# A change to a kernel

A Trainium2 kernel in Tile. Each change is traced through the code before it is run; then its result is given, and at the end why.

## The inputs

From the reference program:

~~~python
D_MODEL = 1024
BATCH = 1
SEQ = 256
DEPTH = 2
CHUNK = 64
GLA_HEADS = 4
GLA_DK = 64
GLA_DV = 128
GLA_RANK = 16
GLA_TAU = 16.0
RET_HEADS = 4
RET_DK = 128
RET_DV = 128
ROPE_BASE = 10000.0
D_FF = 2816
N_EXPERTS = 8
TOP_K = 2
D_FF_EXPERT = 1408
EPS = 1e-6
GLA_QK = GLA_HEADS * GLA_DK
GLA_V = GLA_HEADS * GLA_DV
RET_QK = RET_HEADS * RET_DK
RET_V = RET_HEADS * RET_DV
MIX_WIDTH = GLA_V + RET_V
IN_SPLITS = (GLA_QK, GLA_QK, GLA_V, GLA_V, GLA_RANK, RET_QK, RET_QK, RET_V, RET_V)
IN_WIDTH = sum(IN_SPLITS)
N_DENSE = (DEPTH + 1) // 2
N_MOE = DEPTH // 2
F32 = jnp.float32
GRID_W = 64
CTX_LEN = 256
N_MIXERS = 2
N_A = (DEPTH + 1) // 2
N_B = DEPTH // 2
N_MOD = 9
CONV_DIM = D_MODEL
CONV_W = 3
MLA_HEADS = 8
QK_NOPE = 128
QK_ROPE = 64
QK_HEAD = QK_NOPE + QK_ROPE
V_HEAD = 128
Q_LORA = 256
KV_LORA = 128
QK_SCALE = QK_HEAD ** -0.5
Q_BLOCK = 128
_drawn_inputs = setup_inputs
def setup_inputs(seed=0):
    out = dict(first_inputs(seed))
    for name, value in second_inputs(seed + 1).items():
        if name != "x":
            out[name + "_2"] = value
    return out
def setup_inputs(seed=0):
    import zlib
    import numpy as np
    out = dict(_drawn_inputs(seed))
    spreads = {}
    factors = {'norm_mix_g': 3.217,
     'norm_ffn_g': 2.972,
     'gla_b_alpha': 4.737,
     'gla_norm_g': 8.0,
     'ret_gn_g': 4.397,
     'ret_gn_b': 4.259,
     'ctx_2': 4.111,
     'mla_g_qa_2': 8.0,
     'mla_g_kva_2': 6.75,
     'mla_g_q_2': 8.0,
     'mla_g_k_2': 8.0}
    for name, (base, spread) in spreads.items():
        noise = np.random.default_rng([zlib.crc32(name.encode()), seed]).standard_normal(out[name].shape)
        drawn = base * np.exp(spread * noise) if base else spread * noise
        out[name] = __import__('jax').numpy.asarray(drawn.astype(out[name].dtype))
    for name, factor in factors.items():
        out[name] = (out[name] * factor).astype(out[name].dtype)
    return out
~~~

## The kernel

This version passes the check below. Parts that the changes do not touch are left out, as marked.

~~~python
from contextlib import ExitStack
import numpy as np
import concourse.bass as bass
import concourse.tile as tile
from concourse import mybir
from concourse._compat import with_exitstack
F32 = mybir.dt.float32
F32R = mybir.dt.float32r
I32 = mybir.dt.int32
AF = mybir.ActivationFunctionType
OP = mybir.AluOpType
AX = mybir.AxisListType
D = 1024
KD = 8
TOK = 256
FF = 2816
FE = 1408
NE = 8
EPS = 1e-6
PI = 3.14159265358979323846
C_ID, C_U, C_MF, C_MB, C_LT, C_LS, C_IO, C_P, C_IF = 0, 128, 256, 384, 512, 576, 704, 832, 960
C_RES = 1024
C_ROPE = C_RES
C_DEC = C_ROPE + 512
C_ALL = C_DEC + 4 * 384
# ... lines 26 to 32 stand in the diff
        self.nraw, self.nsplit = nraw, nsplit
        self.units, self.steps, self.deferred, self.behind = [], [], [], []
    def step(self, units, fn, late=False, after=0):
        self.steps.append((len(self.units), len(units), fn, late))
        self.units += units
        self.behind += [after] * len(units)
    def later(self, n, fn):
        self.deferred.append([n, fn])
    def settle(self):
        while self.deferred:
            self.deferred.pop(0)[1]()
    def run(self):
        nc, U = self.nc, self.units
        order = [i for i, u in enumerate(U) if u[1]]
        rank = {u: r for r, u in enumerate(order)}
# ... lines 48 to 51 left out
        for i, u in enumerate(U):
            if self.behind[i]:
                held.append([i, self.behind[i]])
                continue
            seq.append(i)
# ... lines 57 to 61 left out
        def loads():
            while st["load"] < len(U):
# ... lines 64 to 67 left out
                src = U[i][0]
                a, b = src.shape[1], src.shape[2]
                t = self.raw.tile([128, 2048], F32, name="raw")
                v = t[:, :a * b].rearrange("p (a b) -> p a b", a=a)
                nc.sync.dma_start(v, src)
                raws[i] = v
                st["load"] += 1
        def prep(i):
# ... lines 76 to 82 left out
            if layout is not None:
# ... lines 84 to 88 left out
            for pick in (layout[1] if layout is not None else [None]):
                hd, ld, sv = (h, l, v) if pick is None else (pick[0](h), pick[0](l), pick[1](v))
                nc.scalar.copy(hd, sv)
# ... lines 92 to 109 left out
        for a, n, fn, late in self.steps:
# ... lines 111 to 117 left out
            for i in range(a, a + n):
                if U[i][1]:
                    got.append(parts.pop(i))
                else:
                    assert i in raws
                    got.append(raws.pop(i))
# ... lines 124 to 134 left out
            for d in list(self.deferred):
                d[0] -= 1
                if d[0] < 0 and d in self.deferred:
                    self.deferred.remove(d)
                    d[1]()
def kmajor(w, k0, k1, c0, c1):
    return w[k0 * 128:k1 * 128, c0:c1].rearrange("(k p) n -> p k n", p=128)
@with_exitstack
def body(ctx: ExitStack, tc: tile.TileContext, A: dict, out: bass.AP):
    nc = tc.nc
    ps_a = ctx.enter_context(tc.tile_pool(name="psa", bufs=5, space=bass.MemoryType.PSUM))
    ps_m = ctx.enter_context(tc.tile_pool(name="psm", bufs=1, space=bass.MemoryType.PSUM))
    ps_t = ctx.enter_context(tc.tile_pool(name="pst", bufs=2, space=bass.MemoryType.PSUM))
# ... lines 148 to 154 stand in the diff
    def bank():
        return ps_a.tile([128, 512], F32, name="acc")
    def tbank():
        return ps_t.tile([128, 512], F32, name="tb")
    def T():
        return tmp.tile([128, 512], F32, name="T")
    ident = cst.tile([128, 128], F32, name="ident")
    crow = tmp.tile([8, 128], F32, name="crow", bufs=1)
    nc.scalar.dma_start(crow, A["c"].rearrange("o (n p) -> (o n) p", p=128))
    nc.scalar.dma_start(ident, A["consts"][:, C_ID:C_ID + 128])
    def const(pool, a, b):
        t = pool.tile([128, b - a], F32, name=f"const{a}")
        nc.gpsimd.dma_start(t, A["consts"][:, a:b])
        return t
    ones = cst.tile([128, 128], F32, name="ones")
    nc.vector.memset(ones, 1.0)
    pos = tmp.tile([128, 2], I32, name="pos", bufs=1)
# ... lines 172 to 260 stand in the diff
    def act(units, fn, layout=None, late=False):
# ... lines 262 to 268 stand in the diff
    def do(fn):
        S.step([], fn)
    H = cst.tile([128, KD, 512], F32, name="H")
    accs = cst.tile([128, 512], F32, name="accs")
    def rsqrt_ops(ms, n):
        y = tmp.tile([128, 32], F32, name="rs", bufs=2)[:, :n]
        t = tmp.tile([128, 32], F32, name="rst", bufs=2)[:, :n]
        u = tmp.tile([128, 32], F32, name="rsu", bufs=2)[:, :n]
        V = nc.vector
        return y, [
            lambda: V.tensor_scalar(y.bitcast(I32), ms.bitcast(I32), 1, None, op0=OP.logical_shift_right),
            lambda: V.tensor_scalar(y.bitcast(I32), y.bitcast(I32), -1.0, float(0x5f3759df), op0=OP.mult, op1=OP.add),
            lambda: V.tensor_mul(t, y, y),
            lambda: V.tensor_mul(t, t, ms),
            lambda: V.scalar_tensor_tensor(u, t, -10.0 / 3.0, t, op0=OP.add, op1=OP.mult),
            lambda: V.scalar_tensor_tensor(y, u, 5.0, y, op0=OP.add, op1=OP.mult),
            lambda: V.scalar_tensor_tensor(t, y, 9.0 / 64.0, y, op0=OP.mult, op1=OP.mult),
            lambda: V.scalar_tensor_tensor(t, t, -0.1875, ms, op0=OP.mult, op1=OP.mult),
            lambda: V.scalar_tensor_tensor(y, t, 0.5625, y, op0=OP.add, op1=OP.mult),
# ... lines 288 to 293 left out
    def mean_sq(parts, scale):
        ms = tmp.tile([128, 32], F32, name="ms", bufs=2)
        k = 0
        for p in parts:
            n = p.shape[1]
            nc.vector.tensor_scalar(ms[:, k:k + n], p, scale, EPS, op0=OP.mult, op1=OP.add)
            k += n
        return rsqrt(ms[:, :k], k)
    def bcast(dst, cols):
        for i, c in enumerate(cols):
            nc.tensor.transpose(dst[:, i * 128:(i + 1) * 128], c, ident)
    class Stat:
        def __init__(self, off):
            self.off = off
            self.s = slice(off, off + TOK)
            self.pend = self.R = None
        def add(self, m):
            src = H[:, m, self.s]
            if m == 0:
                nc.scalar.activation(accs[:, self.s], src, AF.Square)
                return
            sq = T()[:, :TOK]
            nc.scalar.activation(sq, src, AF.Square)
            if self.pend is not None:
# ... lines 318 to 322 left out
        def mm(self):
            self.p = tbank()
            self.sums(self.p, 0, [accs[:, self.s], self.pend])
        def sums(self, p, b0, src):
            src = [x for x in src if x is not None]
            for j, t_ in enumerate(src):
                for t in range(2):
                    mm(p[:, blk(b0 + t)], t_[:, blk(t)], ones, start=(j == 0 and t == 0 and b0 == 0),
                       stop=(j == len(src) - 1), skip_group_check=True)
        def rs_ops(self):
            ms = tmp.tile([128, 32], F32, name="ms", bufs=2)
            self.r, ops = rsqrt_ops(ms[:, :2], 2)
            src = self.p.rearrange("p (t c) -> p t c", c=128)[:, :2, 0]
            return [lambda: nc.vector.tensor_scalar(ms[:, :2], src, 1.0 / D, EPS, op0=OP.mult, op1=OP.add)] + ops
# ... lines 337 to 339 left out
        def spread(self):
            self.R = tbank()
            bcast(self.R, [self.r[:, t:t + 1].to_broadcast([128, 128]) for t in range(2)])
        def done(self):
            pass
        def modulate(self, hi, lo, a, b):
            def finish(m, t):
                v = T()[:, :TOK]
                nc.scalar.activation(hi[:, m, self.s], t, AF.Identity, scale=a[:, m:m + 1], bias=b[:, m:m + 1])
                if m % 2 == 0:
                    nc.vector.tensor_scalar(v, t, a[:, m:m + 1], b[:, m:m + 1], op0=OP.mult, op1=OP.add)
                else:
                    nc.scalar.activation(v, t, AF.Identity, scale=a[:, m:m + 1], bias=b[:, m:m + 1])
                nc.vector.tensor_sub(lo[:, m, self.s], v, hi[:, m, self.s].bitcast(F32))
            ts = []
            for m in range(KD):
                t = T()[:, :TOK]
                nc.vector.tensor_mul(t, H[:, m, self.s], self.R[:, :TOK])
                ts.append(t)
                if m == 0:
                    finish(0, t)
                    yield 0
                elif m > 1:
                    finish(m - 1, ts[m - 1])
                    yield m - 1
            finish(KD - 1, ts[KD - 1])
            yield KD - 1
    class Final(Stat):
        def __init__(self):
            super().__init__(0)
            self.acc2 = cst.tile([128, TOK], F32, name="acc2")
            self.sq, self.n = [], 0
        def add(self, m):
            for scale in (1.0, vc("final_g", m)):
                sq = T()[:, :TOK]
                nc.scalar.activation(sq, H[:, m, self.s], AF.Square, scale=scale)
                self.sq.append(sq)
        def take(self):
            if self.n == 0 and self.sq:
                self.p = tbank()
            for i, sq in enumerate(self.sq):
                for t in range(2):
                    mm(self.p[:, blk(i % 2 * 2 + t)], sq[:, blk(t)], ones, start=(self.n == 0), stop=True,
                       skip_group_check=True)
                    self.n += 1
            self.sq = []
        def mm(self):
            self.take()
        def rs(self):
            v = self.p.rearrange("p (t c) -> p t c", c=128)[:, :, 0]
            ms = tmp.tile([128, 32], F32, name="ms", bufs=2)
            nc.vector.tensor_scalar(ms[:, 0:2], v[:, 0:2], 1.0 / D, EPS, op0=OP.mult, op1=OP.add)
            nc.vector.tensor_scalar(ms[:, 2:4], v[:, 2:4], 1.0 / D, None, op0=OP.mult)
            nc.vector.scalar_tensor_tensor(ms[:, 2:4], ms[:, 0:2], EPS, ms[:, 2:4], op0=OP.mult, op1=OP.add)
            self.r = rsqrt(ms[:, 0:4], 4)
        def spread(self):
            self.R = tbank()
            bcast(self.R, [self.r[:, i:i + 1].to_broadcast([128, 128]) for i in (2, 3, 0, 1)])
            nc.scalar.copy(self.acc2, self.R[:, TOK:])
        def modulate(self, hi, lo, a, b):
            ag = cst.tile([128, KD], F32, name="A_final")
            nc.vector.tensor_mul(ag, a, vc("final_g", 0, KD))
# ... lines 402 to 415 left out
        mm(o, whi, xhi, start=first, stop=False, skip_group_check=True)
        mm(o, whi, xlo, start=False, stop=False, skip_group_check=True)
        mm(o, wlo, xhi, start=False, stop=last, skip_group_check=True)
    def dot_x(o, xhi, xlo, whi, wlo, first, last):
        mm(o, xhi, whi, start=first, stop=False, skip_group_check=True)
        mm(o, xhi, wlo, start=False, stop=False, skip_group_check=True)
        mm(o, xlo, whi, start=False, stop=last, skip_group_check=True)
# ... lines 423 to 429 left out
    def out_proj(st, w, nk, T_, resid, k0=0, split=False, hook=None, between=None, kouter=False, late=False):
# ... lines 431 to 434 left out
        if True:
            for cg, gi in order:
# ... lines 437 to 439 left out
                def fn(part, cg=cg, gi=gi, ka=ka, kb=kb, hold=hold, sp=sp, last=(gi == len(kg) - 1)):
# ... lines 441 to 445 left out
                    def run(o, j, s, first):
                        for k in range(ka, kb):
                            dot_w(o, whi[:, k - ka, blk(j)], wlo[:, k - ka, blk(j)], ghi[:, k, s], glo[:, k, s],
                                  first=(k == 0 and first), last=(k == nk - 1))
# ... lines 450 to 477 left out
    def swiglu(st, T_, nff, w1, w3, w2, resid, entry, gp, hook=None):
# ... lines 479 to 488 left out
        for pt in range(nparts):
            f0 = pt * nh
            for c0 in range(f0, f0 + nh, 2):
# ... lines 492 to 495 left out
                if c0 == 0:
                    def fn(p1, p3, n=n):
                        st["g"] = gp()
                        nh_ = T_ // TOK
                        B = [[bank() for _ in range(2)] for _ in range(nh_)]
                        def mm_half(h, kcs):
                            for kc in kcs:
                                for i, (whi, wlo) in enumerate((p1, p3)):
                                    for j in range(n):
                                        dot_w(B[h][i][:, half(j)], whi[:, kc, blk(j)], wlo[:, kc, blk(j)],
                                              st["a"][0][:, kc, half(h)], st["a"][1][:, kc, half(h)],
                                              first=(kc == 0 and j == 0), last=(kc == KD - 1))
                        entry(mm_half, lambda h: evac(B[h][0], B[h][1], 0, n, h * TOK, TOK))
# ... lines 509 to 511 left out
                def up(part, nm, hold=hold, n=n):
# ... lines 513 to 515 left out
                    for j in range(n):
                        o = hold[nm][j // per][:, (j % per) * T_:(j % per + 1) * T_]
                        for kc in range(KD):
                            dot_w(o, whi[:, kc, blk(j)], wlo[:, kc, blk(j)], st["a"][0][:, kc], st["a"][1][:, kc],
                                  first=(kc == 0 and j % per == 0), last=(kc == KD - 1))
# ... lines 521 to 571 left out
        def fn(raw):
            for g in range(2):
                p = tbank()
                for j in range(4):
                    nc.tensor.transpose(p[:, blk(j)], raw[:, 0, (g * 4 + j) * 128:(g * 4 + j + 1) * 128], ident)
                (nc.vector.tensor_copy if g else nc.scalar.copy)(
                    H[:, g * 4:g * 4 + 4, off + b * 128:off + b * 128 + 128], p.rearrange("p (j t) -> p j t", j=4))
# ... lines 579 to 604 left out
    def resid_of(gates, stats):
        def resid(m, o, h, last=True):
            g = gates()
            for i in (range(len(g)) if h is None else [h]):
                src = o[:, half(i)] if h is None else o
# ... lines 610 to 614 left out
    def mixer(l, s_in, ab, resid, pre_fill):
        w = A["w_in"][l]
        st, m = {}, {}
        P = {}
# ... lines 619 to 636 left out
        def first(pa, pq):
            ga, q = bank(), bank()
            def mm_half(h, kcs):
                for kc in kcs:
                    ah, al = st["a"][0][:, kc], st["a"][1][:, kc]
                    dot_w(ga[:, 0:256], pa[0][:, kc], pa[1][:, kc], ah, al, first=(kc == 0), last=(kc == KD - 1))
                    for j in range(2):
                        dot_w(q[:, half(j)], pq[0][:, kc, blk(j)], pq[1][:, kc, blk(j)], ah, al,
                              first=(kc == 0 and j == 0), last=(kc == KD - 1))
# ... lines 646 to 651 left out
            def fn(part):
                o = bank()
                for j in range(2):
                    for k in range(KD):
                        dot_w(o[:, half(j)], part[0][:, k, blk(j)], part[1][:, k, blk(j)],
                              st["a"][0][:, k], st["a"][1][:, k], first=(k == 0 and j == 0), last=(k == KD - 1))
                fn_out(o)
            act([kmajor(w, 0, KD, c0, c0 + 256)], fn)
        def stat_x(c0, fn_out, *mid):
            hold = {}
            def mk(u):
                def fn(part):
                    whi, wlo = part
                    if u == 0:
                        hold[0], hold[1] = bank(), bank()
                    for b in range(2):
                        for k in range(4):
                            kc = 4 * u + k
                            dot_x(hold[b], st["a"][0][:, kc, blk(b)], st["a"][1][:, kc, blk(b)], whi[:, k], wlo[:, k],
                                  first=(kc == 0), last=(kc == KD - 1))
                        if u == 1:
                            fn_out(b, hold[b])
                return fn
# ... lines 675 to 689 left out
        def b_piece():
            b = bank()
            first = True
            for t in range(2):
                for p in range(2):
# ... lines 695 to 697 left out
                    first = False
# ... lines 699 to 721 left out
        def score_piece():
            m["S"] = P["p"].tile([128, 1536], F32, name="S")[:, 0:1024].rearrange("p (h t) -> p h t", h=2)
            nc.gpsimd.memset(m["S"], 0.0)
            for kk, qq, mk in (("kf", "qf", C_MF), ("kb", "qb", C_MB)):
                bk = [bank(), bank()]
# ... lines 727 to 737 left out
        def state_piece():
            St = P["p"].tile([128, 3, 2, 128], F32, name="St")
            for n in range(3):
                bk = bank()
# ... lines 742 to 755 left out
        def go_piece():
            m["og"] = P["p"].tile([128, 2, 512], F32, name="og")
            for h in range(2):
                o = bank()
                first = True
                for p in range(2):
                    hd = 2 * p + h
                    for t in range(2):
                        mm(o[:, p * 256 + t * 128:p * 256 + t * 128 + 128], m["gv"][:, t, blk(hd)],
                           m["S"][:, h, blk(p * 2 + t)], start=first, stop=False, skip_group_check=True)
                        first = False
# ... lines 767 to 771 left out
        def head_stats(key, src):
# ... lines 773 to 778 left out
            m[key] = tmp.tile([128, 8], F32, name="hrs", bufs=2)
# ... lines 780 to 789 left out
        def g_norm2():
            st["g"] = a_tiles(P["p"], TOK)
            for i in range(2):
                R = tbank()
# ... lines 794 to 803 left out
            def fn(b, o):
                x = o.rearrange("p (h c) -> p h c", h=4)
                x1, x2 = x[:, :, 0:64], x[:, :, 64:128]
                c = trig[:, 0, b][:, None, :].to_broadcast([128, 4, 64])
                s = trig[:, 1, b][:, None, :].to_broadcast([128, 4, 64])
                ta, tb = T(), T()
                va = ta.rearrange("p (u h c) -> p u h c", u=2, h=4)
                vb = tb.rearrange("p (u h c) -> p u h c", u=2, h=4)
                nc.vector.tensor_mul(va[:, 0], x1, c)
                nc.vector.tensor_mul(va[:, 1], x2, c)
                nc.vector.tensor_mul(vb[:, 0], x2, s)
                nc.vector.tensor_mul(vb[:, 1], x1, s)
                tag = f"rq{b}" if name == "rq" else "qk"[b]
                r = P["p"].tile([128, 512], F32, name=tag).rearrange("p (h u c) -> p h u c", h=4, u=2)
                nc.gpsimd.tensor_sub(r[:, :, 0], va[:, 0], vb[:, 0])
                nc.gpsimd.tensor_add(r[:, :, 1], va[:, 1], vb[:, 1])
                m[name, b] = r.rearrange("p h u c -> p h (u c)")
            return fn
        def rot_tr(name, scale):
            def fn():
                m[name] = P["p"].tile([128, 4, 256], F32, name=f"{name}T")
                for b in range(2):
                    t = tbank()
                    for h in range(4):
                        nc.tensor.transpose(t[:, blk(h)], m[name, b][:, h], ident)
                    nc.scalar.activation(m[name][:, :, blk(b)], t.rearrange("p (h t) -> p h t", h=4), AF.Copy, scale=scale)
# ... lines 830 to 870 left out
            def fn(o):
                m[dst, i] = P["p"].tile([128, 512], F32, name={"sg0": "sg0", "sg2": "sg2", "srg0": "kb", "srg2": "rq0"}[f"{dst}{i}"])
                nc.scalar.activation(m[dst, i], o, AF.Silu)
# ... lines 874 to 904 left out
    def moe(s_in, s_out, ab, resid, context):
        st, m = {}, {}
        P = {}
# ... lines 908 to 995 left out
        def rest():
            n = nc.values_load(m["mi"][0:1, 0:1], min_val=0, max_val=TOK)
            with tc.If(n > 128):
                with tc.tile_pool(name="rest", bufs=1) as r:
                    over = r.tile([128, 2, NE], F32, name="over")
                    nc.vector.scalar_tensor_tensor(over, m["slot"], 127.5, m["ig"][:, :, 128:136], op0=OP.is_gt, op1=OP.mult)
                    for e in range(NE):
# ... lines 1003 to 1007 left out
                        for f in range(11):
# ... lines 1009 to 1012 left out
                                raw = r.tile([128, KD, 128], F32, name="raw")
# ... lines 1014 to 1029 left out
                            for c in range(KD):
                                dot_w(ob[c // 2][:, half(c % 2)], parts[2][0][:, c], parts[2][1][:, c], gh, gl,
                                      first=(f == 0 and c % 2 == 0), last=(f == 10))
# ... lines 1033 to 1043 left out
        def back(p):
            m["oht", p] = P["p"].tile([128, 2, TOK], F32R, name="oht", bufs=2)
            m["gs", p] = P["p"].tile([128, 2], F32, name="gs", bufs=2)
            for i in range(2):
                t = tbank()
                tv = t[:, 0:272].rearrange("p (b c) -> p b c", b=2)
                for b in range(2):
                    mm(tv[:, b], m["oh"][:, b, i].bitcast(F32), m["ig"][:, b], start=(b == 0), stop=True,
                       skip_group_check=True)
# ... lines 1053 to 1090 left out
            def fn():
                t = tbank()
                for j in range(n):
                    nc.tensor.transpose(t[:, blk(j)], v[:, blk(j)], ident)
                hi, lo = m["g", e]
                tv = t[:, :n * 128].rearrange("p (k s) -> p k s", k=n)
                split_to(hi[:, c:c + n], lo[:, c:c + n], tv)
# ... lines 1098 to 1106 left out
        for e in range(NE):
# ... lines 1108 to 1111 left out
            for cg, (c0, c1) in enumerate(((0, 512), (512, 1024), (1024, FE))):
                n = (c1 - c0) // 128
                for nm, w in ((1, W1), (3, W3)):
                    for u in range(2):
                        def fn(part, e=e, p=p, i=i, cg=cg, n=n, nm=nm, u=u, hold=hold, idx=cg * 4 + (nm == 3) * 2 + u):
                            whi, wlo = part
                            if idx == 0:
                                m["g", e] = [P["p"].tile([128, 11, 128], F32R, name=f"g{q}") for q in range(2)]
                            if u == 0:
                                hold[nm] = bank()
                            xh, xl = m["xg", e]
                            for k in range(4):
                                kc = 4 * u + k
                                dot_x(hold[nm][:, :n * 128], xh[:, kc], xl[:, kc], whi[:, k], wlo[:, k],
                                      first=(kc == 0), last=(kc == KD - 1))
                            for f in plan.pop((e, idx), []):
                                f()
                            if nm == 3 and u == 1:
                                s, v = T()[:, :n * 128], T()[:, :n * 128]
                                nc.scalar.activation(s, hold[1][:, :n * 128], AF.Silu)
                                nc.vector.tensor_mul(v, s, hold[3][:, :n * 128])
                                at(e, idx + 1, turn(4 * cg, n, v, e))
# ... lines 1134 to 1137 left out
                    def fn(part, e=e, p=p, i=i, cg=cg, gi=gi, ka=ka, kb=kb, yb=yb, idx=12 + cg * 3 + gi):
                        whi, wlo = part
                        if gi == 0:
                            yb[cg] = bank()
                        gh, gl = m["g", e]
                        for k in range(ka, kb):
                            dot_x(yb[cg], gh[:, k], gl[:, k], whi[:, k - ka], wlo[:, k - ka], first=(k == 0), last=(k == 10))
                        for f in plan.pop((e, idx), []):
                            f()
                        if gi == 2:
                            if i == 0 and cg == 0:
                                m["yn", p] = [P["p"].tile([128, 2, D], F32R, name=f"yn{q}") for q in range(2)]
                            yh, yl = m["yn", p]
                            s = slice(cg * 512, cg * 512 + 512)
                            g = m["gs", p][:, i:i + 1]
                            v = T()
                            nc.scalar.activation(yh[:, i, s], yb[cg], AF.Copy, scale=g)
                            nc.scalar.activation(v, yb[cg], AF.Copy, scale=g)
                            nc.vector.tensor_sub(yl[:, i, s], v, yh[:, i, s].bitcast(F32))
# ... lines 1157 to 1174 left out
    def mla(ab, stats, resid):
        P = {}
# ... lines 1177 to 1267 left out
        def uq(part0, part1):
# ... lines 1269 to 1271 left out
            for h2 in range(4):
                bn, bt = bank(), bank()
                for j in range(2):
                    xh, xl = m["cqh"][0][:, half(j)], m["cqh"][1][:, half(j)]
                    whi, wlo = parts[j][0][:, 0], parts[j][1][:, 0]
                    for hh in range(2):
                        dot_w(bn[:, half(hh)], whi[:, blk(2 * h2 + hh)], wlo[:, blk(2 * h2 + hh)], xh, xl,
                              first=(j == 0 and hh == 0), last=(j == 1))
# ... lines 1280 to 1322 left out
        def ukv(part):
# ... lines 1324 to 1327 left out
            def ksums(h):
                for t in range(4):
                    mm(pk[:, blk(t)], ksq[h][:, blk(t)], m["win"][:, 0, 128 - h:256 - h], start=False, stop=(h == 7),
                       skip_group_check=True)
            for h in range(8):
# ... lines 1333 to 1335 left out
                if h == 0:
                    qsums(*m["sums"])
                    chain("qrs", m["sums"][1], 2)
                    for t in range(4):
                        mm(pk[:, blk(t)], m["kr2"][0:64, blk(t)], ones[0:64, :], start=(t == 0), stop=False,
                           skip_group_check=True)
# ... lines 1342 to 1373 left out
        def pair_rows(rs, h2, n, eng):
            rp = T()[:, :n * 128]
            src = rs[:, :, 2 * h2:2 * h2 + 2]
# ... lines 1377 to 1382 left out
        def qfin(h2):
            rs = m["qrs"]
            R = tbank()
# ... lines 1386 to 1394 left out
        def kfin(h2):
            rs = m["krs"]
            for hh in range(2):
                h = 2 * h2 + hh
                R = tbank()
# ... lines 1400 to 1431 left out
        def attend(h, pt):
            if h == 4:
                st["g"][0].parts.append(P["b"].tile([128, 4, TOK], F32R, name="qn0"))
# ... lines 1435 to 1439 left out
        def head(h):
            def fn():
                if h == 0:
                    st["g"] = (Halves(P["b"].tile([128, 4, TOK], F32R, name="ghi")),
                               P["b"].tile([128, KD, TOK], F32R, name="glo"))
                nxt = h // 2 + 1
                if h % 2 == 0 and nxt < 4:
                    qrows(nxt)
                    krows(nxt)
                if h < 8:
                    pend[h] = [scores(h, 0)]
                pt = turn(pend.pop(h - 1)) if h > 0 else None
                if h < 8:
                    shares(*pend[h][0])
                    pend[h].append(scores(h, 1))
                if nxt < 4:
                    if h % 2 == 0:
                        qfin(nxt)
                        ktail(nxt)
                    else:
                        kfin(nxt)
                        qrope(nxt)
                if h > 0:
                    attend(h - 1, pt)
                if h < 8:
                    shares(*pend[h][1])
                if h in (6,7):
                    S.ahead(1)
# ... lines 1468 to 1470 left out
        out_proj(st, A["mla_w_o_2"][0], KD, TOK, resid, kouter=True, between=head(8))
        do(close_pool)
        do(close_pool)
    def conv(stats, ab, resid, hook):
        P = {}
        st, m = {}, {}
        w = A["sc_w_in_2"][0]
# ... lines 1478 to 1486 left out
        fill(1, 2)
        for m2 in range(4):
            hold = {}
            def products(nm, part, hs, kcs, hold=hold):
                whi, wlo = part
                for kc in kcs:
                    for h in hs:
                        for j in range(2):
                            dot_w(hold[nm, h][:, half(j)], whi[:, kc, blk(j)], wlo[:, kc, blk(j)],
                                  st["a"][0][:, kc, half(h)], st["a"][1][:, kc, half(h)],
                                  first=(kc == 0 and j == 0), last=(kc == KD - 1))
            def alloc(nm, hold=hold):
                for h in range(2):
                    hold[nm, h] = bank()
            def out_c(hold=hold):
                for h in range(2):
                    hold["cs", h] = T()
                    nc.scalar.copy(hold["cs", h], hold["c", h])
            def out_u(m2=m2, hold=hold):
                for h in range(2):
# ... lines 1507 to 1509 left out
                    y = hold["y", h] = T()
                    for j in range(2):
                        v = y[:, half(j)]
                        wc = lambda tap: vc("sc_conv_2", tap * 8 + 2 * m2 + j)
                        nc.scalar.activation(v, cu[:, j, 1:257], AF.Copy, scale=wc(1))
                        nc.vector.scalar_tensor_tensor(v, cu[:, j, 0:256], wc(0), v, op0=OP.mult, op1=OP.add)
                        nc.vector.scalar_tensor_tensor(v, cu[:, j, 2:258], wc(2), v, op0=OP.mult, op1=OP.add)
# ... lines 1517 to 1522 left out
            def unit(nm, m2=m2):
                c0 = {"b": 0, "c": D, "u": 2 * D}[nm] + m2 * 256
                return kmajor(w, 0, KD, c0, c0 + 256)
            if m2 == 0:
                def fn(pc_, pu, alloc=alloc, products=products, out_c=out_c, out_u=out_u):
                    alloc("c")
                    alloc("u")
                    def mm_half(h, kcs):
                        for kc in kcs:
                            products("c", pc_, [h], [kc])
                            products("u", pu, [h], [kc])
                    entry_of(st, stats, ab)(mm_half)
                    out_c()
                    out_u()
# ... lines 1537 to 1553 left out
        out_proj(st, A["sc_w_out_2"][0], KD, 512, resid, split=True, hook=hook)
        do(close_pool)
    def ffn(name, stats, ab, w1, w3, w2, resid, pre_fill, hook=None):
        P = {}
# ... lines 1558 to 1565 left out
        if T_ == TOK:
            fill(pre_fill[0], 2)
# ... lines 1568 to 1570 left out
        fill(pre_fill[1], 2)
# ... lines 1572 to 1574 left out
        swiglu(st, T_, 22, w1, w3, w2, resid, entry_of(st, stats, ab), gp, hook)
        do(close_pool)
    def taker(s):
        def hook():
            s.mm()
            s.rs()
        return hook
    load_tokens(A["x"][0], 0, 0)
    load_tokens(A["x"][0], 0, 1)
    s_a = Stat(0)
    def first_stats():
        s_a.mm()
        s_a.rs()
        s_a.spread()
    for k in range(KD):
        do(lambda k=k: s_a.add(k))
    fill(2)
    do(first_stats)
    do(angles)
    fill(3)
    do(lambda: S.ahead(2))
    fill(3, 2)
    do(vectors)
    stat = s_a
    s_c = Stat(TOK)
    def context():
        load_tokens(A["ctx_2"][0], TOK, 0)
        load_tokens(A["ctx_2"][0], TOK, 1)
        def squares():
            for k in range(KD):
                s_c.add(k)
            s_c.flush()
        do(squares)
    for l in range(2):
        cols = {}
        def ab_of(which, l=l, cols=cols):
            def fn():
                if which not in cols:
                    g = vc("norm_mix_g" if which == 0 else "norm_ffn_g", 8 * l, 8)
                    cols[which] = [(scale_cols(f"1{l}{which}", g, getmod(1, l, 3 * which + 1)[:, 0]),
                                    getmod(1, l, 3 * which)[:, 0])]
                return cols[which]
# ... lines 1617 to 1623 left out
        if l == 0:
            rate(0.65)
            ffn("ffn_a", [s_f], ab_of(1), A["ffn_w1"][0], A["ffn_w3"][0], A["ffn_w2"][0], r2, (2, 2))
# ... lines 1627 to 1632 left out
    fill(2, 2)
    stats = [stat, s_c]
    for l in range(2):
        cols = {}
        def ab_of2(which, n=2, l=l, cols=cols):
            def fn():
                if which not in cols:
                    cols[which] = [(scale_cols(f"2{l}{which}{i}", vc("g_norm_2", 24 * l + 8 * which, 8),
                                               getmod(2, l, 3 * which + 1)[:, i]), getmod(2, l, 3 * which)[:, i])
                                   for i in range(n)]
                return cols[which]
            return fn
        def gate_of(which, n=2, l=l, cols=cols):
            def fn():
                k = ("g", which)
                if k not in cols:
                    g = getmod(2, l, 3 * which + 2)
                    cols[k] = [g[:, i] if which == 1 else half_cols(f"2{l}{which}{i}", g[:, i]) for i in range(n)]
                return cols[k]
# ... lines 1652 to 1656 left out
        ffn(f"ffn_b{l}", stats, ab_of2(0), A["ffn_w1_2"][l, 0], A["ffn_w3_2"][l, 0], A["ffn_w2_2"][l, 0],
# ... lines 1658 to 1660 left out
        if l == 0:
# ... lines 1662 to 1667 left out
            ffn("ffn_c0", stats, ab_of2(2), A["ffn_w1_2"][l, 1], A["ffn_w3_2"][l, 1], A["ffn_w2_2"][l, 1],
                resid_of(gate_of(2), new), (0, 1), taker(new[0]))
            stats = new
        else:
            rate(0.0)
            new = [Stat(0)]
            mla(ab_of2(1), stats, resid_of(gate_of(1, 1), new))
            need((2, l, 3))
            need((2, l, 4))
            ffn("ffn_c1", new, ab_of2(2, 1), A["ffn_w1_2"][l, 1], A["ffn_w3_2"][l, 1], A["ffn_w2_2"][l, 1],
                resid_of(gate_of(2, 1), None), (4, 0))
    def store():
        for b in range(2):
            o = rawp.tile([128, 2048], F32, name="raw")
            for g in range(2):
                p = tbank()
                for j in range(4):
                    nc.tensor.transpose(p[:, blk(j)], H[:, g * 4 + j, blk(b)], ident)
                (nc.vector.tensor_copy if g else nc.scalar.copy)(o[:, g * 512:(g + 1) * 512], p)
# ... lines 1687 to 1694 stand in the diff
    i = np.arange(128)
    c[:, C_ID:C_ID + 128] = np.eye(128)
    same = (i[:, None] // 64) == (i[None, :] // 64)
    c[:, C_U:C_U + 128] = np.where(same & (i[:, None] <= i[None, :]), 1.0 / 16, 0.0)
    c[:, C_MF:C_MF + 128] = same & (i[None, :] >= i[:, None])
    c[:, C_MB:C_MB + 128] = same & (i[None, :] < i[:, None])
    for a in range(0, 128, 32):
        for f in range(16):
            c[a + 16 + f, C_P + a + f] = -1.0
            c[a + f, C_P + a + 16 + f] = 1.0
    half = np.arange(64, dtype=np.float32)
    c[:, C_IF:C_IF + 64] = np.power(10000.0, (-(half / np.float32(64))).astype(np.float64)).astype(np.float32)
    c[:, C_LS:C_LS + 128] = i[:, None] < i[None, :]
    c[:, C_IO:C_IO + 128] = i[None, :]
    e = np.arange(8)
    c[:, C_LT:C_LT + 64] = (e[None, :] < e[:, None]).astype(np.float32).reshape(-1)
    t = np.arange(256)
    inv = np.power(10000.0, (-(np.arange(16, dtype=np.float32) / np.float32(16))).astype(np.float64)).astype(np.float32)
    rows = (t // 64).astype(np.float32)
    cols = (t % 64).astype(np.float32)
    ang = np.stack([rows[None, :] * inv[:, None], cols[None, :] * inv[:, None]]).astype(np.float64)
    cos = np.repeat(np.cos(ang)[:, None], 2, axis=1).reshape(64, 256)
    sin = np.repeat(np.sin(ang)[:, None], 2, axis=1).reshape(64, 256)
    c[:, C_ROPE:C_ROPE + 256] = np.tile(cos, (2, 1))
    c[:, C_ROPE + 256:C_ROPE + 512] = np.tile(sin, (2, 1))
    lg = np.log(1.0 - 2.0 ** (-5.0 - np.arange(4)))
    s = t[:, None]
    d = t[None, :]
    for h in range(4):
        m = np.where(s // 64 == d // 64, np.exp(lg[h] * np.abs(d - s)), np.where(s // 64 < d // 64,
                     np.exp(lg[h] * np.abs(d - s)), 0.0))
        o = C_DEC + h * 384
        c[:, o:o + 256] = m[0:128]
# ... lines 1728 to 1738 stand in the diff
            r += n
    return v
def kernel(**inputs):
    import concourse.bacc as _bacc
    from concourse.bass_utils import run_bass_kernel_spmd as _run
    nc = _bacc.Bacc("TRN2", target_bir_lowering=False, num_devices=1)
    arrays, aps = {}, {}
    named = [(n, np.ascontiguousarray(inputs[n])) for n in _INS] + [("consts", _constants()), ("vecs", _vectors(inputs))]
    for name, a in named:
        arrays[f"in_{name}_dram"] = a
        aps[name] = nc.dram_tensor(f"in_{name}_dram", a.shape, mybir.dt.from_np(a.dtype), kind="ExternalInput").ap()
    out = nc.dram_tensor("out_0_dram", (1, TOK, D), F32, kind="ExternalOutput").ap()
    with tile.TileContext(nc) as tc:
# ... lines 1752 to 1754 left out
~~~

## The check

Each version is built for the chip and then run in the instruction-level simulator with its race detector on. The run must end, and the outputs must be finite and agree with the reference within bounds. A version can fail by a data race, a semaphore race, a deadlock, NaN or inf, wrong values, a read of memory that it has not written, or a refusal by the build. The simulator fills memory that was never written with NaN and refuses most reads of bytes that still belong to an earlier tile. Tile gives a tile its slot at its first write; tiles of one tag take their slots in the order in which the code first writes them, while other ready work may be reordered; a deadlock over slots is found when the kernel is built.

## Change 1, to the kernel above

~~~diff
--- before.py
+++ after.py
@@ -26,7 +26,9 @@
 VECS = [[("norm_mix_g", 16), ("norm_ffn_g", 16), ("final_g", 8), ("gla_norm_g", 8), ("ret_gn_g", 8), ("ret_gn_b", 8),
          ("g_norm_2", 48)],
         [("c_2", 8), ("c_ctx_2", 8), ("sc_conv_2", 24), ("mla_g_qa_2", 2), ("mla_g_kva_2", 1), ("mla_g_q_2", 2),
-         ("mla_g_k_2", 2)]]
+         ("mla_g_k_2", 2), ("b_mod_2_0", 72)],
+        [("ada_b", 96)],
+        [("b_mod_2_1", 72)]]
 class Stream:
     def __init__(self, nc, raw, split, nraw, nsplit):
         self.nc, self.raw, self.split = nc, raw, split
@@ -148,7 +150,7 @@
     cst = ctx.enter_context(tc.tile_pool(name="cst", bufs=1))
     rawp = ctx.enter_context(tc.tile_pool(name="rawp", bufs=5))
     splp = ctx.enter_context(tc.tile_pool(name="splp", bufs=3))
-    tmp = ctx.enter_context(tc.tile_pool(name="tmp", bufs=6))
+    tmp = ctx.enter_context(tc.tile_pool(name="tmp", bufs=5))
     ctx.enter_context(tc.manual_schedule())
     S = Stream(nc, rawp, splp, 5, 3)
     mm = nc.tensor.matmul
@@ -172,89 +174,112 @@
     nc.gpsimd.dma_start(pos, A["positions"].rearrange("o (t p) -> p (o t)", p=128), allow_slow_non_contiguous=True)
     inv = T()
     nc.gpsimd.dma_start(inv[:, :64], A["consts"][:, C_IF:C_IF + 64])
-    col, VT, rows = {}, {}, []
-    for g in range(2):
-        t = T()
-        nc.gpsimd.dma_start(t[:, :128], A["vecs"][g * 128:(g + 1) * 128, :])
+    col = {}
+    rows = T()
+    nc.gpsimd.dma_start(rows.rearrange("p (g c) -> p g c", g=4), A["vecs"].rearrange("(g p) c -> p g c", p=128))
+    for g, names in enumerate(VECS):
         r = 0
-        for name, n in VECS[g]:
-            col[name] = (g, r)
+        for name, n in names:
+            col[name] = g * 128 + r
             r += n
-        rows.append(t)
+    VT = cst.tile([128, 512], F32, name="vec")
     def vc(name, i, n=1):
-        g, r = col[name]
-        return VT[g][:, r + i:r + i + n]
-    cond1 = cst.tile([128, KD, 32], F32, name="cond1")
-    cond2 = cst.tile([128, KD, 32], F32, name="cond2")
-    nc.vector.memset(cond1, 0.0)
-    nc.vector.memset(cond2, 0.0)
-    brow = cst.tile([128, 512], F32, name="brow")
-    nc.vector.memset(brow, 0.0)
+        return VT[:, col[name] + i:col[name] + i + n]
+    cond = cst.tile([128, KD, 32], F32, name="cond")
+    nc.vector.memset(cond, 0.0)
+    one = cst.tile([128, 35], F32, name="one")
+    nc.vector.memset(one, 0.0)
+    nc.vector.memset(one[:, 2:3], 1.0)
     pc = tbank()
     nc.tensor.transpose(pc[:, 0:8], crow, ident[0:8, 0:8])
-    nc.scalar.activation(cond1[:, :, 0], pc[:, 0:8], AF.Silu)
+    nc.scalar.activation(cond[:, :, 0], pc[:, 0:8], AF.Silu)
     def vectors():
-        for g in range(2):
-            p = tbank()
-            nc.tensor.transpose(p[:, :128], rows[g][:, :128], ident)
-            VT[g] = cst.tile([128, 128], F32, name=f"vec{g}")
-            nc.vector.tensor_copy(VT[g], p[:, :128])
-        nc.scalar.activation(cond2[:, :, 0], vc("c_2", 0, 8), AF.Silu)
-        nc.scalar.activation(cond2[:, :, 1], vc("c_ctx_2", 0, 8), AF.Silu)
+        p = tbank()
+        for g in range(4):
+            nc.tensor.transpose(p[:, g * 128:(g + 1) * 128], rows[:, g * 128:(g + 1) * 128], ident)
+        nc.vector.tensor_copy(VT, p)
+        nc.scalar.activation(cond[:, :, 1], vc("c_2", 0, 8), AF.Silu)
+        nc.scalar.activation(cond[:, :, 2], vc("c_ctx_2", 0, 8), AF.Silu)
     MOD = {}
     queue = []
     def getmod(*key):
         if key not in MOD:
             S.settle()
         return MOD[key]
-    def mod_steps(key, w, b, c0, ncols, cond, nvec):
-        R = ncols // 4
-        kpu = 2048 // ncols
-        nblk = R // 128
-        state = {}
-        def finish():
-            row = brow
+    def mod_steps(key, w, bias, off, c0, ci, nvec):
+        state = {"acc": None, "started": False}
+        def columns():
             p = tbank()
-            for q in range(nblk):
-                nc.tensor.transpose(p[:, q * 128:(q + 1) * 128], row[:, q * 128:(q + 1) * 128], ident)
-            m = cst.tile([128, nvec, ncols // 128], F32, name=f"mod_{key}")
-            pv = p[:, :nblk * 128].rearrange("p (b j i) -> p i j b", j=4, i=32)
+            nc.tensor.transpose(p[:, 0:128], state["row"], ident)
+            v, half_ = divmod(c0 // 512, 2)
+            mk_ = (key[0], key[1], v)
+            if half_ == 0:
+                state["m"] = HALF[mk_] = cst.tile([128, nvec, KD], F32, name=f"mod{key[0]}{key[1]}{v}")
+            m = HALF[mk_]
+            pv = p[:, 0:128].rearrange("p (j i) -> p i j", j=4)[:, ci:ci + nvec]
+            o = col[bias] + off + c0 // 128
+            nc.vector.tensor_add(m[:, :, 4 * half_:4 * half_ + 4], pv,
+                                 VT[:, o:o + 4][:, None, :].to_broadcast([128, nvec, 4]))
+            if half_:
+                MOD[mk_] = m
+        def to_row():
+            row = state["row"] = tmp.tile([128, 128], F32, name="mrow", bufs=1)
+            nc.scalar.copy(row, state["bank"][:, 0:128])
+            S.later(1, columns)
+        def reduce():
+            bk, acc = state["bank"], state["acc"]
             for i in range(nvec):
-                nc.vector.tensor_copy(m[:, i].rearrange("p (j b) -> p j b", j=4), pv[:, i])
-            for v in range(ncols // D):
-                MOD[key[0], key[1], c0 // D + v] = m[:, :, 8 * v:8 * v + 8]
+                e = one[:, 2 - ci - i:34 - ci - i]
+                for j in range(4):
+                    mm(bk[32 * j:32 * j + 32, 0:128], e, acc[:, i, j * 128:(j + 1) * 128],
+                       start=(i == 0 and not state["started"]), stop=(i == nvec - 1), skip_group_check=True)
+            to_row()
         def mk(u):
-            def fn(raw):
+            def fn(raw, pe):
                 if u == 0:
+                    S.settle()
                     state["bank"] = ps_m.tile([128, 512], F32, name="mod")
-                if u == 2:
-                    for i in range(nvec):
-                        nc.gpsimd.dma_start(brow[i:128:32, :R], b[c0:c0 + ncols].rearrange("(j r) -> j r", j=4))
                 bk = state["bank"]
-                for k in range(kpu):
-                    kc = u * kpu + k
-                    for j in range(4):
-                        mm(bk[32 * j:32 * j + 32, :R], cond[:, kc, :], raw[:, k, j * R:(j + 1) * R],
-                           start=(kc == 0), stop=(kc == KD - 1))
-                if (u + 1) * kpu == KD:
-                    nc.vector.tensor_add(brow[:, :R], bk[:, :R], brow[:, :R])
-                    S.later(1, finish)
+                if pe:
+                    for k in range(4):
+                        kc = 4 * u + k
+                        for j in range(4):
+                            mm(bk[32 * j:32 * j + 32, 0:128], cond[:, kc, :], raw[:, k, j * 128:(j + 1) * 128],
+                               start=(not state["started"]), stop=(kc == KD - 1 and state["acc"] is None),
+                               skip_group_check=True)
+                        state["started"] = True
+                else:
+                    first = state["acc"] is None
+                    if first:
+                        state["acc"] = tmp.tile([128, 2, 512], F32, name="acc", bufs=1)
+                    acc = state["acc"]
+                    for k in range(4):
+                        for i in range(nvec):
+                            c = cond[:, 4 * u + k, ci + i:ci + i + 1]
+                            if first and k == 0:
+                                nc.scalar.activation(acc[:, i], raw[:, k], AF.Copy, scale=c)
+                            else:
+                                nc.vector.scalar_tensor_tensor(acc[:, i], raw[:, k], c, acc[:, i], op0=OP.mult, op1=OP.add)
+                if u == 1:
+                    if state["acc"] is None:
+                        to_row()
+                    else:
+                        S.later(1, reduce)
             return fn
-        for u in range(KD // kpu):
-            src = w[u * kpu * 128:(u + 1) * kpu * 128, c0:c0 + ncols].rearrange("(k p) n -> p k n", p=128)
-            queue.append((key, src, mk(u)))
+        for u in range(2):
+            queue.append((key, w[u * 512:(u + 1) * 512, c0:c0 + 512].rearrange("(k p) n -> p k n", p=128), mk(u)))
+    HALF = {}
     for l in range(2):
-        for g in range(3):
-            mod_steps((1, l, g), A["ada_w"][l], A["ada_b"][l], g * 2048, 2048, cond1, 1)
+        for g in range(12):
+            mod_steps((1, l, g // 4), A["ada_w"][l], "ada_b", 48 * l, g * 512, 0, 1)
     for l in range(2):
-        for g in range(4):
-            mod_steps((2, l, g), A["w_mod_2"][l], A["b_mod_2"][l], g * 2048, 2048, cond2, 2)
-        mod_steps((2, l, 4), A["w_mod_2"][l], A["b_mod_2"][l], 8192, 1024, cond2, 2)
+        for g in range(18):
+            mod_steps((2, l, g // 4), A["w_mod_2"][l], f"b_mod_2_{l}", 0, g * 512, 1, 2)
     pace = {"rate": 0.0, "due": 0.0}
-    def fill(n, after=0):
+    def fill(n, after=0, pe=True):
         for _ in range(min(n, len(queue))):
             key, src, fn = queue.pop(0)
-            S.step([(src, False)], fn, after=after)
+            S.step([(src, False)], lambda raw, fn=fn: fn(raw, pe), after=after)
     def need(key):
         while any(q[0] == key for q in queue):
             fill(1, 2)
@@ -262,7 +287,7 @@
         S.step([(u, True, layout) for u in units], fn, late)
         pace["due"] += pace["rate"]
         if pace["due"] >= 1:
-            fill(int(pace["due"]))
+            fill(int(pace["due"]), 0, False)
             pace["due"] -= int(pace["due"])
     def rate(r):
         pace["rate"], pace["due"] = r, 0.0
@@ -1687,8 +1712,8 @@
             nc.sync.dma_start(out[0, b * 128:(b + 1) * 128, :], o[:, 0:1024])
     do(store)
     S.run()
-_INS = ['x', 'c', 'positions', 'ada_w', 'ada_b', 'w_in', 'gla_w_alpha', 'gla_b_alpha', 'w_out', 'ffn_w1', 'ffn_w3',
-        'ffn_w2', 'router_w', 'moe_w1', 'moe_w3', 'moe_w2', 'ctx_2', 'w_mod_2', 'b_mod_2', 'ffn_w1_2', 'ffn_w3_2',
+_INS = ['x', 'c', 'positions', 'ada_w', 'w_in', 'gla_w_alpha', 'gla_b_alpha', 'w_out', 'ffn_w1', 'ffn_w3',
+        'ffn_w2', 'router_w', 'moe_w1', 'moe_w3', 'moe_w2', 'ctx_2', 'w_mod_2', 'ffn_w1_2', 'ffn_w3_2',
         'ffn_w2_2', 'sc_w_in_2', 'sc_w_out_2', 'mla_w_a_2', 'mla_w_uq_2', 'mla_w_ukv_2', 'mla_w_o_2']
 def _constants():
     c = np.zeros((128, C_ALL), np.float32)
@@ -1728,11 +1753,14 @@
         c[:, o + 256:o + 384] = m[128:256, 128:256]
     return c
 def _vectors(inputs):
-    v = np.zeros((256, 128), np.float32)
-    for g in range(2):
+    v = np.zeros((512, 128), np.float32)
+    for g, names in enumerate(VECS):
         r = g * 128
-        for name, n in VECS[g]:
-            a = np.asarray(inputs[name]).reshape(-1)
+        for name, n in names:
+            if name.startswith("b_mod_2_"):
+                a = np.asarray(inputs["b_mod_2"])[int(name[-1])]
+            else:
+                a = np.asarray(inputs[name]).reshape(-1)
             if name in ("mla_g_q_2", "mla_g_k_2"):
                 a = np.concatenate([a, a[128:192]])
             v[r:r + n] = a.reshape(n, 128)
~~~

### Trace

1. Hunks in order.
- `VECS`: groups 2 and 3 are added; group 1 gains `b_mod_2_0`.
- `tmp` default `bufs` goes from 6 to 5; this touches tag `T`.
- One `rows` T tile [128,512] replaces two. `VT` becomes [128,512]. `cond` merges `cond1` and `cond2`. `one` [128,35] is new, and `brow` is removed.
- `vectors`: four transposes into one `tbank`, one copy.
- `mod_steps`: 512-column pieces of two units each, with a PE path and an ACT/DVE path. New tags are `mrow` and `acc` in `tmp`. PSUM is `mod` (psm) and `tb`.
- `fill` gains `pe`; paced fills use `pe=False`, `after=0`.
- `_INS` drops the two biases; `_vectors` grows to 512 rows.

2. Group sizes. Group 0: 16+16+8+8+8+8+48 = 112. Group 1: 8+8+24+2+1+2+2+72 = 119. Group 2: 96 rows, 48 per layer (6·1024/128), which matches `48 * l`. Group 3: 72 = 9·1024/128. All are at most 128. The host array is zero-filled, so the DMA writes all 512 columns of `rows`, and the transposes and copy fill all of `VT`.

3. Bias index `o = col[bias] + off + c0 // 128`.
- `ada_b`, l=0, g=0: o = 256.
- l=1, g=11: 256+48+44 = 348..351, inside 256..351.
- `b_mod_2_0`, g=17: 128+47+68 = 243..246.
- `b_mod_2_1`, g=17: 384+68 = 452..455.
All are in range.

4. PE path. Quadrant j receives `cond[:, kc, :]`ᵀ times columns c0+128j.., so row 32j+i holds condition i. After the transpose, p[t, 32j+i] is condition i at column c0+128j+t. `"p (j i) -> p i j"` sliced at `ci:ci + nvec` gives chunk c0//128+j, the same index as `VT[:, o+j]`. `m[:, :, 4*half_+j]` is the chunk within vector v = g//2, so the layout [128, nvec, 8] of the old `MOD` is kept. Columns 3..31 of `cond` are zero from the memset.

5. Start flags. `state["started"] = True` sits after the j loop, so all four quadrants get `start` at k=0. The Trainium skill, PSUM — Partial Sum Buffer, states that a first matmul clears the written-bits of the bank only on the quadrants it writes, and that groups in different quadrants of one bank are independent. The four groups therefore do not clear each other. All four use K=128, so they are column tiles of one row tile.

6. Selector. `one` is 1.0 in column 2 on every partition. `e = one[:, 2-ci-i:34-ci-i]` has its 1 at local column ci+i. For (ci,i) = (0,0), (1,0), (1,1) the slices are 2:34, 1:33 and 0:32, inside 35 columns. The matmul sums `acc[:, i]` over partitions into row ci+i, the row `columns` reads. `acc[p,i,n]` is Σ_k raw[p,k,n]·cond[p,4u+k,ci+i], which is the wanted contraction.

7. Mixed pieces.
- PE then DVE: u=0 sets started. At u=1 `first` is true, ACT writes `acc[:, i]` at k=0, and `reduce` adds with start false.
- DVE then PE: u=1 starts the group, and `reduce` adds afterwards.
- DVE twice: `reduce` starts at i=0, writing all 32 rows of each quadrant, and i=1 adds.
In each case all of `bk[:, 0:128]` is written before `to_row` copies it. For nvec=1 `acc[:, 1]` is neither written nor read.

8. Single-slot tags. Can a new `mod`, `acc` or `mrow` tile be first written while its predecessor's reader comes later? `S.settle()` at u=0 drains `reduce`, then the `columns` that `reduce` appends, because the `while` loop rereads the list. All readers of the old tiles precede the new allocation, and this cycle closes.

9. Is `VT` written before `columns` reads it? This read is new: the old `finish` never touched `VT`. The step list is 2 token loads, 8 `s_a.add`, `fill(2)`, `first_stats`, `angles`, `fill(3)`, `S.ahead(2)`, `fill(3, 2)`, `vectors`. The first `fill(2)` now holds both units of piece (1,0,g=0), on the PE path. At u=1 `state["acc"] is None`, so `to_row` runs and queues `S.later(1, columns)`.

10. Countdown. At the end of that step d[0] goes 1→0 and nothing fires. At the end of `first_stats` it goes 0→-1, and `columns` runs. Should the left-out lines 124 to 134 skip the countdown, the `S.settle()` at u=0 of the next piece, in `fill(3)`, fires it, still ahead of `do(vectors)`. So `nc.vector.tensor_add(..., VT[:, 256:260]...)` is traced before `nc.vector.tensor_copy(VT, p)`, the only write of `VT`.

11. Could `run` move these steps? `after` feeds `behind`, which reorders the unit sequence `seq`, while `for a, n, fn, late in self.steps` walks the steps in list order. These units have `after=0` and `late=False`. Lines 111 to 117 are left out. In the old code the eight fills finished one key only at the eighth unit, and its `finish` needed no `VT`.

12. Further early readers. Piece g=1 takes fills 3 and 4, and its `columns` fires by the u=0 settle of g=2 (fill 5). Piece g=2's fires at fill 7. They read `VT[:, 260:264]` and `VT[:, 264:268]`. Both reads and the later write sit on VectorE, and the dependency in trace order is read before write, so every schedule reads unwritten bytes. The tile also has no slot until its first write, so a build refusal of the read is conceivable; the Trainium skill does not say.

13. `cond` columns 1 and 2. Early PE pieces read them as zeros from the memset, and `vectors` overwrites them later. The rows produced are unused for ci=0, so no fault arises here.

14. Tag `T` at 5 slots. `inv` and `rows` now hold two long-lived slots instead of three. In `modulate` at most t(m), t(m−1) and v are live, and `Final.add` holds a few until `take`. `conv` holds `cs` ×2 and `y` ×2 plus whatever lines 1507 to 1509 allocate, which is left out. A slot deadlock cannot be shown from the printed lines.

15. Space per partition. Added: `acc` 4096, `mrow` 512, `VT` +1024, `one` about 140. Removed: one T slot 2048, `brow` 2048, one `cond` 1024. The net is about +650 bytes, and the total cannot be formed.

16. Fill counts. Key (1,0,·) still has 8 units per key, and key (2,l,4) has 4. The eight fills before `vectors` complete vectors 0 and 1, as before, provided the last `columns` is settled by `getmod`.

17. Weighing. The arithmetic, the start flags and the single-slot tags close. The read of `VT` in `columns`, ahead of `vectors`, is certain on every schedule and comes early. A slot deadlock from five T slots or a shortage of space would be met earlier, at the build, but neither is shown. The forecast is a read of never-written memory at the first `tensor_add` in `columns`, with NaN in the first modulation vectors as the next most likely form.

Verdict before the run: it reads memory that it has not written, or goes out of bounds (chance of passing: 4 in 100).

### Result

The version read memory that it had not written, or went out of bounds.

~~~text
RuntimeError: Attempt to read data for sbuf tensor vec_90 (id: 12) accessed memory that's uninitialized
~~~

## Trying a fix

Steps 9 and 10 found this fault. The `vec` in `vec_90` is the name of the tile `VT`, whose sole write stands in `vectors`; the `tensor_add` in `columns` reads it first. The message names no columns. `do(vectors)` must precede the first `fill(2)`, which covers step 12's readers too.

~~~diff
--- before.py
+++ after.py
@@ -1614,4 +1614,5 @@
     for k in range(KD):
         do(lambda k=k: s_a.add(k))
+    do(vectors)
     fill(2)
     do(first_stats)
@@ -1620,5 +1621,4 @@
     do(lambda: S.ahead(2))
     fill(3, 2)
-    do(vectors)
     stat = s_a
     s_c = Stat(TOK)
~~~

Every piece now follows the copy that fills all 512 columns of `VT`, and `cond` is complete before the first product. `rows` leaves its T slot sooner, `vectors` needs one `tbank` between steps that likely hold none, and no tile grows. The remaining risk is a second fault behind the first: the unrun selector path of `reduce`, mixed pieces, or an order in a left-out line. The traced arithmetic closes there, so a pass is likely. Chance of passing: 85 in 100.

The patched version passed the check.

The run confirms that the copy in `vectors` had to come earlier, and that no second fault shows in the simulator; the patched version was not run on a chip. The patch cures the fault. "must precede the first `fill(2)`" asks too much: the copy need only be traced before the first `columns`, which u=1 queues. Given up is issuing the first piece's products ahead of the vector load and transposes.

## Why change 1 failed

The case turns on a rule from the code and the run: steps are traced in list order, and a read traced before its tile's first write finds unwritten bytes. In the original kernel the late `do(vectors)` was safe because nothing in `mod_steps` read `VT`: the bias came by DMA into `brow`, the last unit of a key added the product to it, and `finish` only transposed that row and copied the result out.

On a chip (not run), the code implies harm: stale SBUF bytes would replace `ada_b` in 12 chunks of layer 0's modulation.

The trace in hindsight. Steps 9 and 10 decided it, and both hold. Step 10's countdown and step 11's ordering leaned on left-out parts of `run`, although the printed `S.settle()` at u=0 carries the finding without the countdown.

The message settles step 12's doubt: the build accepted the early read and the simulator refused it. The failing version itself was built and reached the simulator, so neither the slot deadlock on five `T` slots (step 14) nor the space shortage (step 15) was there; the patched version built as well. Its pass agrees with steps 2 to 8 in the simulator only.

To carry over. When a change adds a read of a shared tile to a deferred callback, or shortens the number of steps after which that callback fires, count through the step list to its first firing and check that the step writing the tile stands earlier.
